# A change to a kernel

A Trainium2 kernel in Tile. Each change is traced through the code before it is run; then its result is given, and at the end why.

## The reference

~~~python
import jax, jax.numpy as jnp
from jax import lax
import numpy as np
D_MODEL = 1024
BATCH = 1
SEQ = 1024
DEPTH = 1
DEC_BATCH = 1
DEC_SEQ = 32
PAST_LEN = 1024
CHUNK = 64
GLA_HEADS = 4
GLA_DK = 128
GLA_DV = 256
GLA_KEY = GLA_HEADS * GLA_DK
GLA_VAL = GLA_HEADS * GLA_DV
GLA_RANK = 16
GLA_TAU = 16.0
CONV_DIM = D_MODEL
CONV_W = 3
D_FF = -(-8 * D_MODEL // (3 * 256)) * 256
N_MOD = 6
EPS = 1e-6
IN_SIZES = (GLA_KEY, GLA_KEY, GLA_VAL, GLA_VAL, GLA_RANK, CONV_DIM, CONV_DIM, CONV_DIM, D_MODEL, D_MODEL)
IN_DIM = sum(IN_SIZES)
kernel_name = 'streaming_gla_shortconv_hybrid'
def rmsnorm(x, g):
    xf = x.astype(jnp.float32)
    xf = xf * lax.rsqrt(jnp.mean(xf * xf, axis=-1, keepdims=True) + EPS)
    return (xf * g.astype(jnp.float32)).astype(x.dtype)
def gla_recurrence(q, k, v, la, S0):
    Bn, L = q.shape[0], q.shape[1]
    blk = min(CHUNK, L)
    n = L // blk
    def to_blocks(t):
        return jnp.moveaxis(t.reshape((Bn, n, blk) + t.shape[2:]), 1, 0)
    mask = jnp.tril(jnp.ones((blk, blk), bool))[None, :, :, None, None]
    def step(S, inp):
        qb, kb, vb, lb = inp
        bcum = jnp.cumsum(lb, axis=1)
        diff = bcum[:, :, None] - bcum[:, None]
        decay = jnp.exp(jnp.where(mask, diff, -jnp.inf))
        scores = jnp.einsum('bihd,bjhd,bijhd->bhij', qb, kb, decay)
        o = (jnp.einsum('bhij,bjhv->bihv', scores, vb)
             + jnp.einsum('bihd,bhdv->bihv', qb * jnp.exp(bcum), S))
        blast = bcum[:, -1]
        S = (jnp.exp(blast)[..., None] * S
             + jnp.einsum('bjhd,bjhv->bhdv', kb * jnp.exp(blast[:, None] - bcum), vb))
        return S, o
    S, o = lax.scan(step, S0, (to_blocks(q), to_blocks(k), to_blocks(v), to_blocks(la)))
    o = jnp.moveaxis(o, 0, 1).reshape(Bn, L, GLA_HEADS, GLA_DV)
    return S, o
def causal_conv(u, prev, conv_w, conv_b):
    L = u.shape[1]
    up = jnp.concatenate([prev.astype(u.dtype), u], axis=1)
    y = up[:, 0:L] * conv_w[0] + up[:, 1:L + 1] * conv_w[1] + up[:, 2:L + 2] * conv_w[2] + conv_b
    return y, up[:, L:]
def token_mixer(h, S0, conv_prev, w_in, w_alpha, b_alpha, gla_norm_g, w_gla_out, conv_w, conv_b, w_conv_out, w_o):
    Bn, L, _ = h.shape
    z = h @ w_in
    q, k, v, g, a, cb, cc, ch, ga, gb = jnp.split(z, list(np.cumsum(IN_SIZES)[:-1]), axis=-1)
    q = q.reshape(Bn, L, GLA_HEADS, GLA_DK).astype(jnp.float32) * (GLA_DK ** -0.5)
    k = k.reshape(Bn, L, GLA_HEADS, GLA_DK).astype(jnp.float32)
    v = v.reshape(Bn, L, GLA_HEADS, GLA_DV).astype(jnp.float32)
    la = jax.nn.log_sigmoid((a @ w_alpha + b_alpha).astype(jnp.float32)) / GLA_TAU
    la = la.reshape(Bn, L, GLA_HEADS, GLA_DK)
    S_new, o = gla_recurrence(q, k, v, la, S0.astype(jnp.float32))
    o = o * lax.rsqrt(jnp.mean(o * o, axis=-1, keepdims=True) + EPS) * gla_norm_g.astype(jnp.float32)
    o = o.reshape(Bn, L, GLA_VAL).astype(h.dtype) * jax.nn.silu(g)
    y_a = o @ w_gla_out
    conv, new_buf = causal_conv(cc * ch, conv_prev, conv_w, conv_b)
    y_b = (cb * conv) @ w_conv_out
    merged = jax.nn.sigmoid(ga) * y_a + jax.nn.sigmoid(gb) * y_b
    return merged @ w_o, S_new, new_buf
def layer(x, c, S0, conv_prev, p):
    (w_mod, b_mod, norm1_g, w_in, w_alpha, b_alpha, gla_norm_g, w_gla_out,
     conv_w, conv_b, w_conv_out, w_o, norm2_g, w_ffn_in, w_ffn_out) = p
    mod = (c @ w_mod + b_mod)[:, None, :]
    sh1, sc1, g1, sh2, sc2, g2 = jnp.split(mod, N_MOD, axis=-1)
    h = rmsnorm(x, norm1_g) * (1 + sc1) + sh1
    m, S_new, buf = token_mixer(h, S0, conv_prev, w_in, w_alpha, b_alpha, gla_norm_g, w_gla_out,
                                conv_w, conv_b, w_conv_out, w_o)
    x = x + g1 * m
    h = rmsnorm(x, norm2_g) * (1 + sc2) + sh2
    gt, upv = jnp.split(h @ w_ffn_in, 2, axis=-1)
    x = x + g2 * ((jax.nn.silu(gt) * upv) @ w_ffn_out)
    return x, S_new, buf
def setup_inputs(seed: int = 0) -> dict:
    key = jax.random.key(seed)
    ks = jax.random.split(key, 24)
    f32 = jnp.float32
    D = D_MODEL
    def nrm(k, shape, scale):
        return jax.random.normal(k, shape, f32) * scale
    return {
        'x_prompt': nrm(ks[0], (BATCH, SEQ, D), 1.0),
        'x_sample': nrm(ks[1], (DEC_BATCH, DEC_SEQ, D), 1.0),
        'c_prompt': nrm(ks[2], (BATCH, D), 1.0),
        'c_sample': nrm(ks[3], (DEC_BATCH, D), 1.0),
        'state_gla': nrm(ks[4], (DEPTH, DEC_BATCH, GLA_HEADS, GLA_DK, GLA_DV), 0.5),
        'cache_conv': nrm(ks[5], (DEPTH, DEC_BATCH, CONV_W - 1, CONV_DIM), 1.0),
        'w_mod': nrm(ks[6], (DEPTH, D, N_MOD * D), 0.5 * D ** -0.5),
        'b_mod': nrm(ks[7], (DEPTH, N_MOD * D), 0.02),
        'norm1_g': 1.0 + nrm(ks[8], (DEPTH, D), 0.02),
        'w_in': nrm(ks[9], (DEPTH, D, IN_DIM), D ** -0.5),
        'w_alpha': nrm(ks[10], (DEPTH, GLA_RANK, GLA_KEY), GLA_RANK ** -0.5),
        'b_alpha': nrm(ks[11], (DEPTH, GLA_KEY), 0.02),
        'gla_norm_g': 1.0 + nrm(ks[12], (DEPTH, GLA_DV), 0.02),
        'w_gla_out': nrm(ks[13], (DEPTH, GLA_VAL, D), GLA_VAL ** -0.5),
        'conv_w': nrm(ks[14], (DEPTH, CONV_W, CONV_DIM), CONV_W ** -0.5),
        'conv_b': nrm(ks[15], (DEPTH, CONV_DIM), 0.02),
        'w_conv_out': nrm(ks[16], (DEPTH, CONV_DIM, D), CONV_DIM ** -0.5),
        'w_o': nrm(ks[17], (DEPTH, D, D), D ** -0.5),
        'norm2_g': 1.0 + nrm(ks[18], (DEPTH, D), 0.02),
        'w_ffn_in': nrm(ks[19], (DEPTH, D, 2 * D_FF), D ** -0.5),
        'w_ffn_out': nrm(ks[20], (DEPTH, D_FF, D), D_FF ** -0.5),
        'norm_f_g': 1.0 + nrm(ks[21], (D,), 0.02),
    }
def reference(x_prompt, x_sample, c_prompt, c_sample, state_gla, cache_conv, w_mod, b_mod, norm1_g,
              w_in, w_alpha, b_alpha, gla_norm_g, w_gla_out, conv_w, conv_b, w_conv_out, w_o,
              norm2_g, w_ffn_in, w_ffn_out, norm_f_g):
    Bp = x_prompt.shape[0]
    yp, ys = x_prompt, x_sample
    sp_list, cp_list, ss_list, cs_list = [], [], [], []
    for l in range(DEPTH):
        p = (w_mod[l], b_mod[l], norm1_g[l], w_in[l], w_alpha[l], b_alpha[l], gla_norm_g[l],
             w_gla_out[l], conv_w[l], conv_b[l], w_conv_out[l], w_o[l], norm2_g[l],
             w_ffn_in[l], w_ffn_out[l])
        S0_p = jnp.zeros((Bp, GLA_HEADS, GLA_DK, GLA_DV), jnp.float32)
        buf0_p = jnp.zeros((Bp, CONV_W - 1, CONV_DIM), x_prompt.dtype)
        yp, sp, cp = layer(yp, c_prompt, S0_p, buf0_p, p)
        ys, ss, cs = layer(ys, c_sample, state_gla[l], cache_conv[l], p)
        sp_list.append(sp)
        cp_list.append(cp)
        ss_list.append(ss)
        cs_list.append(cs)
    y_prompt = rmsnorm(yp, norm_f_g)
    y_sample = rmsnorm(ys, norm_f_g)
    state_gla_p = jnp.stack(sp_list)
    cache_conv_p = jnp.stack(cp_list)
    state_gla_s = jnp.stack(ss_list)
    cache_conv_s = jnp.stack(cs_list)
    return (y_prompt, y_sample, state_gla_p, cache_conv_p, state_gla_s, cache_conv_s)
_drawn_inputs = setup_inputs
def setup_inputs(seed=0):
    import zlib
    import numpy as np
    out = dict(_drawn_inputs(seed))
    spreads = {}
    factors = {'b_alpha': 5.162, 'gla_norm_g': 8.0, 'conv_b': 8.0, 'norm2_g': 5.624, 'norm_f_g': 2.766}
    for name, (base, spread) in spreads.items():
        noise = np.random.default_rng([zlib.crc32(name.encode()), seed]).standard_normal(out[name].shape)
        drawn = base * np.exp(spread * noise) if base else spread * noise
        out[name] = __import__('jax').numpy.asarray(drawn.astype(out[name].dtype))
    for name, factor in factors.items():
        out[name] = (out[name] * factor).astype(out[name].dtype)
    return out
~~~

## The kernel

This version passes the check below. Parts that the changes do not touch are left out, as marked.

~~~python
from contextlib import ExitStack
import concourse.bass as bass
import concourse.tile as tile
from concourse import mybir
from concourse._compat import with_exitstack
F32 = mybir.dt.float32
F32R = mybir.dt.float32r
U8 = mybir.dt.uint8
AF = mybir.ActivationFunctionType
ALU = mybir.AluOpType
P = 128
D = 1024
KT = D // P
S = 1024
DS = 32
T = S + DS
NB = 3
BO = (0, 384, 768, T)
BW = 384
H = 4
DK = 128
DV = 256
RANK = 16
DFF = 2816
FT = DFF // P
EPS = 1e-6
QSCALE = DK ** -0.5
ITAU = 1.0 / 16.0
LEVELS = (64, 32, 16, 8, 4, 2, 1)
FC = 6
PARTS = (2, 2, 2, 2)
CW = 264
NCH = T // CW
NE = 7
NDT = 7
DVE_ADD = (5,)
KKB = 3
VSB = 1
EBB = 2
NRM = 5
DGL = 4
SSETS = 1
DTB = 1
ORDER2 = "p0 p1 p2 p3 p4 p5 p6 p7 s0 s1 w0 s2 s3 w1 s4 h0 h1 h2 s5 h3 s6 h4 s7 h5 h6 h7 c1".split()
W_LO = ('dve', 'pool')
W1_LO = ('pool', 'dve', 'pool', 'pool')
ORDER = "x0 w0 c0 m0 x1 c1 m1 x2 w1 x3 c2 m2 x4 w2 w3 g0 c4 c3 g1 x5 m3 m4 x6 x7 s0 s1 g2 g3 c5 m5 c7 c6 m6 g4 m7 g5 g6 g7".split()
Q0, K0, G0, CB0, CC0, CH0, GA0, GB0 = 0, 4, 8, 16, 24, 32, 40, 48
def blk(b):
    return slice(BO[b], BO[b + 1])
def wd(b):
    return BO[b + 1] - BO[b]
def ck(c):
    return slice(c * CW, (c + 1) * CW)
# ... lines 55 to 83 left out
):
    nc = tc.nc
    const = ctx.enter_context(tc.tile_pool(name="const", bufs=1))
    wp = ctx.enter_context(tc.tile_pool(name="wp", bufs=2))
    r1 = ctx.enter_context(tc.tile_pool(name="r1", bufs=16))
    psm = ctx.enter_context(tc.tile_pool(name="psm", bufs=4, space=bass.MemoryType.PSUM))
    psx = ctx.enter_context(tc.tile_pool(name="psx", bufs=4, space=bass.MemoryType.PSUM))
    dram = ctx.enter_context(tc.tile_pool(name="dram", bufs=1, space=bass.MemoryType.DRAM))
    def f(t):
        return t.bitcast(F32)
    q_d = dram.tile([P, H, T], F32, name="q_d")
    k_d = dram.tile([P, H, T], F32, name="k_d")
    b_d = dram.tile([P, H, T], F32, name="b_d")
    v_d = dram.tile([T, H * DV], F32, name="v_d")
    o_d = dram.tile([P, 2 * H, T], F32, name="o_d")
    c_d = [dram.tile([P, T], F32, name=f"c_d{j}") for j in range(KT)]
    mg_d = [dram.tile([P, T], F32, name=f"mg_d{j}") for j in range(KT)]
    sb_d = [dram.tile([P, T], F32, name=f"sb_d{j}") for j in range(KT)]
    ident = const.tile([P, P], F32, name="ident")
    ones = const.tile([P, P], F32, name="ones")
    masks = const.tile([P, 2 * len(LEVELS) + 1, P], U8, name="masks")
    epst = const.tile([P, 1], F32, name="epst")
    bmod = const.tile([P, 48], F32, name="bmod")
    ngs = const.tile([P, 3, KT], F32, name="ngs")
    glag = const.tile([P, 2], F32, name="glag")
    convp = const.tile([P, 4, KT], F32, name="convp")
    balpha = const.tile([P, H], F32, name="balpha")
    mods = const.tile([P, 2, 48], F32, name="mods")
    cco = const.tile([P, 2, KT, 2], F32, name="cco")
    nc.vector.memset(ones, 1.0)
    nc.vector.memset(epst, EPS)
    def mm(ps, lhsT, rhs, start, stop):
        nc.tensor.matmul(ps, lhsT, rhs, start=start, stop=stop)
    def split(raw, hi, lo, hi_eng="act", lo_eng="pool"):
        if hi_eng == "act":
            nc.scalar.copy(hi, raw)
        else:
            nc.vector.tensor_copy(hi, raw)
        if lo_eng == "pool":
            nc.gpsimd.tensor_tensor(lo, raw, f(hi), op=ALU.subtract)
        else:
            nc.vector.tensor_tensor(lo, raw, f(hi), op=ALU.subtract)
    uid = [0]
    def nm(s):
        uid[0] += 1
        return f"{s}_{uid[0]}"
    pin = [False]
    def load(dst, src):
        ins = nc.sync.dma_start(dst, src)
        if pin[0]:
            tc.keep_in_program_order(ins)
    def raw_half(n, w=P):
        return wp.tile([P, n, w], F32, tag="raw", name=nm("raw"), bufs=4)
    def load_w(ap, nk=KT, w=P, hi_eng="act", lo_eng="pool", hl=None):
        if hl is None:
            hi = wp.tile([P, nk, w], F32R, tag="whi", name=nm("whi"), bufs=3)
            lo = wp.tile([P, nk, w], F32R, tag="wlo", name=nm("wlo"), bufs=3)
        else:
            hi, lo = hl
        for k0, k1 in ((0, (nk + 1) // 2), ((nk + 1) // 2, nk)):
            raw = raw_half(k1 - k0, w)
            load(raw, ap[:, k0:k1, :])
            split(raw, hi[:, k0:k1, :], lo[:, k0:k1, :], hi_eng, lo_eng)
        return hi, lo
    def gemm_block(ps, w, act, b, ks):
        hi, lo = w
        n = len(ks)
        for i, k in enumerate(ks):
            ah, al = act[k]
            mm(ps[:, : wd(b)], hi[:, k, :], ah[:, blk(b)], i == 0, False)
            mm(ps[:, : wd(b)], hi[:, k, :], al[:, blk(b)], False, False)
            mm(ps[:, : wd(b)], lo[:, k, :], ah[:, blk(b)], False, i == n - 1)
    def gemm(w, act, evac, nk=KT, blocks=range(NB)):
        for b in blocks:
            ps = psm.tile([P, 512], F32, tag="m", name=nm("ps"))
            gemm_block(ps, w, act, b, list(range(nk)))
            evac(b, ps[:, : wd(b)])
    with tc.tile_pool(name="p1", bufs=1) as p1:
        SL = "s"
        NSL = 9
        cb = p1.tile([P, 2, D], F32, name="cb")
        b1 = const.tile([P, KT], F32, name="b1")
        am1 = const.tile([P, 2, KT], F32, name="am1")
        am2 = const.tile([P, 2, KT], F32, name="am2")
# ... lines 168 to 170 left out
        warm = p1.tile([P, 1], F32, name="warm")
        nc.scalar.activation(warm, epst, AF.Sqrt)
        nc.vector.tensor_scalar(b1, bmod[:, 8:16], 1.0, None, op0=ALU.add)
        def cond(s):
            if s:
                load(cb[:, s, :], c_row[:, s * D : (s + 1) * D].to_broadcast([P, D]))
                return
            crow = p1.tile([1, D], F32, tag="wm", name=nm("crow"), bufs=5)
            load(crow, c_row[:, s * D : (s + 1) * D])
            for i in range(2):
                ps = psm.tile([P, 512], F32, tag="m", name=nm("pscb"))
                mm(ps, ones[0:1, :], crow[:, i * 512 : (i + 1) * 512], True, True)
                nc.vector.tensor_copy(cb[:, s, i * 512 : (i + 1) * 512], ps)
        pin[0] = True
        cond(0)
        def mod_tile(j, s=None):
            wm = p1.tile([P, D], F32, tag="wm", name=nm("wm"), bufs=5)
            load(wm, w_modT[j])
            for st in (0, 1) if s is None else (s,):
                junk = p1.tile([P, D], F32, tag="junk", name=nm("junk"), bufs=1)
                nc.vector.tensor_tensor_reduce(
                    junk, wm, cb[:, st, :], 1.0, 0.0, ALU.mult, ALU.add, mods[:, st, j : j + 1]
                )
        def scale_col(k, s):
            mod_tile(8 + k, s)
            nc.vector.tensor_scalar(
                am1[:, s, k : k + 1], mods[:, s, 8 + k : 9 + k], b1[:, k : k + 1], ngs[:, 0, k : k + 1],
                op0=ALU.add, op1=ALU.mult,
            )
        def shift_col(k, s):
            mod_tile(k, s)
            nc.vector.tensor_tensor(mods[:, s, k : k + 1], mods[:, s, k : k + 1], bmod[:, k : k + 1], op=ALU.add)
        HW = BO[2]
        xs, sqs, xm, ws = [], [], [], []
        ssq0 = p1.tile([P, T], F32, tag="sq", name="ssq0", bufs=4)
        def load_x(k):
            x = p1.tile([P, T], F32, tag=SL, name=f"x{k}", bufs=NSL)
            load(x, xT[k])
            xs.append(x)
            if k == 0:
                nc.scalar.activation(ssq0, x, AF.Square)
                sqs.append(ssq0)
                return
            sq = p1.tile([P, T], F32, tag="sq", name=nm("sq"), bufs=4)
            nc.scalar.activation(sq, x, AF.Square)
            (nc.vector if k in DVE_ADD else nc.gpsimd).tensor_tensor(ssq0, ssq0, sq, op=ALU.add)
        def scaled(k):
            hi, lo = (r1.tile([P, HW], F32R, tag="r1", name=nm("xm")) for _ in range(2))
            nc.scalar.activation(hi, xs[k][:, :HW], AF.Copy, scale=am1[:, 0, k : k + 1])
            nc.vector.scalar_tensor_tensor(
                lo, xs[k][:, :HW], am1[:, 0, k : k + 1], f(hi), op0=ALU.mult, op1=ALU.subtract
            )
            xm.append((hi, lo))
        def kmajor(pss, w3, act, k):
            ah, al = act
            for (i, b), t in pss.items():
                hi, lo = w3[i]
                ps = t[:, : wd(b)]
                mm(ps, hi[:, k, :], ah[:, blk(b)], k == 0, False)
                mm(ps, hi[:, k, :], al[:, blk(b)], False, False)
                mm(ps, lo[:, k, :], ah[:, blk(b)], False, k == KT - 1)
        def banks(keys):
            return {(i, b): ((psm, psx)[b]).tile([P, 512], F32, tag="mx"[b], name=nm("psk")) for i, b in keys}
        msc = p1.tile([P, 9], F32, name="msc")
        nc.gpsimd.memset(msc, 1.0)
        rstds = []
        def sums():
            psq = psx.tile([P, 512], F32, tag="x", name="psq")
            for c in range(9):
                n = min(P, T - c * P)
                for i, sq in enumerate(sqs):
                    mm(psq[:n, c : c + 1], sq[:, c * P : c * P + n], ones[:, 0:1], i == 0, i == len(sqs) - 1)
            nc.scalar.activation(msc[:, 0:8], psq[:, 0:8], AF.Sqrt, bias=epst, scale=1.0 / D)
            nc.scalar.activation(msc[:DS, 8:9], psq[:DS, 8:9], AF.Sqrt, bias=epst[:DS], scale=1.0 / D)
            nc.vector.reciprocal(msc, msc)
        def spread():
            rstd = p1.tile([P, T], F32, tag="sq", name="rstd", bufs=4)
            rstds.append(rstd)
            for c0, c1 in ((0, 4), (4, 8), (8, 9)):
                psb = psx.tile([P, 512], F32, tag="x", name=nm("psb"))
                n = min(P, T - c0 * P)
                for c in range(c0, c1):
                    mm(psb[:, (c - c0) * P : (c - c0) * P + n], msc[:, c : c + 1].to_broadcast([P, P]), ident[:, :n], True, True)
                w = (c1 - c0 - 1) * P + n
                nc.scalar.copy(rstd[:, c0 * P : c0 * P + w], psb[:, :w])
        pss = banks(((0, 0), (0, 1), (1, 0), (1, 1), (2, 0), (2, 1), (3, 0)))
        for item in ORDER:
# ... lines 258 to 264 left out
            elif kind == "w":
                hl = [p1.tile([P, KT, P], F32R, name=nm("hl")) for _ in range(2)] if k == 3 else None
# ... lines 267 to 273 left out
        xsm = p1.tile([P, KT, DS], F32, name="xsm")
        hs = p1.tile([P, KT, 2, DS], F32R, name="hs")
        def modulate_sample(k):
            xr, (hi, lo) = xsm[:, k, :], h[k]
            bias, scale = mods[:, 1, k : k + 1], am1[:, 1, k : k + 1]
            nc.scalar.activation(hi[:, S:T], xr, AF.Identity, bias=bias, scale=scale)
            nc.scalar.activation(xr, xr, AF.Identity, bias=bias, scale=scale)
            nc.vector.tensor_tensor(lo[:, S:T], xr, f(hi[:, S:T]), op=ALU.subtract)
            nc.gpsimd.tensor_copy(hs[:, k, 0, :], f(hi[:, S:T]))
            nc.gpsimd.tensor_copy(hs[:, k, 1, :], f(lo[:, S:T]))
        stk = []
        for i in range(4):
            tag, bufs = ("sq", 4) if i < 3 else (SL, NSL)
            stk.append(p1.tile([P, T], F32, tag=tag, name=nm("st"), bufs=bufs))
# ... lines 288 to 290 left out
        for item in ORDER2:
# ... lines 292 to 300 left out
            else:
                hi, lo = (r1.tile([P, T + 2], F32R, tag="r1", name=nm("h")) for _ in range(2))
# ... lines 303 to 315 left out
        def evac_to(dst_d, hd, scale):
            st = p1.tile([P, T], F32, tag=SL, name=nm("st"), bufs=NSL)
            def ev(b, ps):
                nc.scalar.activation(st[:, blk(b)], ps, AF.Copy, scale=scale)
                if b == NB - 1:
                    nc.scalar.dma_start(dst_d[:, hd, :], st)
            return ev
        pss = banks(((0, 1), (1, 0), (1, 1), (2, 0), (2, 1)))
# ... lines 324 to 332 left out
        war = p1.tile([P, KT, RANK], F32, tag="wm", name="war", bufs=5)
        wa = p1.tile([P, KT, 6, RANK], F32R, name="wa")
# ... lines 335 to 339 left out
        alr = p1.tile([6 * RANK, H * DK], F32, tag="wm", name="alr", bufs=5)
        al = p1.tile([6 * RANK, H * DK], F32R, name="al")
# ... lines 342 to 353 left out
        A = p1.tile([6 * RANK, T], F32R, tag="sq", name="A", bufs=4)
        for b in range(NB):
# ... lines 356 to 358 left out
            ps = psm.tile([P, 512], F32, tag="m", name=nm("psa"))
# ... lines 360 to 369 left out
        for m0, m1 in ((0, 8), (8, 15)):
            mf = p1.tile([P, 8, P], F32, tag="wm", name=nm("mf"), bufs=5)
            nc.scalar.dma_start(mf[:, : m1 - m0, :], masks_in[:, m0:m1, :])
            nc.vector.tensor_copy(masks[:, m0:m1, :], mf[:, : m1 - m0, :])
        cm = p1.tile([P, T], F32, tag=SL, name="cm", bufs=NSL)
        nc.vector.memset(cm, 1.0)
        nc.vector.memset(cm[:, 0 : S + 1 : P], 0.0)
        def decay(hd):
            ta = p1.tile([P, T], F32, tag=SL, name=nm("ta"), bufs=NSL)
            tb = p1.tile([P, T], F32, tag=SL, name=nm("tb"), bufs=NSL)
            for b in range(NB):
                ps = psx.tile([P, 512], F32, tag="x", name=nm("psl"))
# ... lines 382 to 390 left out
            td = p1.tile([P, T], F32, tag=SL, name=nm("td"), bufs=NSL)
# ... lines 392 to 399 left out
        def some_mods(n):
            for _ in range(n):
                if later:
                    mod_tile(later.pop(0))
        def head_tail(i):
            hi, lo = load_w(w_in[K0 + i])
            st = stk[i]
            ps = psm.tile([P, 512], F32, tag="m", name=nm("ps"))
# ... lines 408 to 413 left out
            bc = p1.tile([P, 1], F32, tag="bc", name=nm("bc"), bufs=2)
# ... lines 415 to 419 left out
        def group_tail(i):
            gemm(load_w(w_in[Q0 + i]), h, evq[i], blocks=(2,))
        tails = [(group_tail, i) for i in range(2)] + [(head_tail, i) for i in range(4)]
        for hd in range(H):
            decay(hd)
            vw = []
            for half in range(2):
                hi = wp.tile([P, 4, DV], F32R, tag="whi", name=nm("vhi"), bufs=3)
                lo = wp.tile([P, 4, DV], F32R, tag="wlo", name=nm("vlo"), bufs=3)
# ... lines 429 to 433 left out
            for tt in range(9):
                n = P if tt < 8 else DS
                sl = slice(tt * P, tt * P + n)
                ps = psm.tile([P, 512], F32, tag="m", name=nm("psv"))
# ... lines 438 to 450 left out
                vst = p1.tile([P, DV], F32, tag="vst", name=nm("vst"), bufs=3)
# ... lines 452 to 470 left out
    with tc.tile_pool(name="gl", bufs=1) as gl:
        ones_r = gl.tile([P, P], F32R, name="ones_r")
        nc.vector.tensor_copy(ones_r, ones)
        def mview(mask_index, heads):
            return masks[:, mask_index : mask_index + 1, :].to_broadcast([P, heads, P])
        s_sb = []
        for i in range(SSETS):
            pr = []
            for ab in range(2):
                t = gl.tile([P, H, P], F32, name=f"s_sb{i}{ab}")
# ... lines 481 to 483 left out
        def gt(shape, tag, bufs, dt=F32):
            return gl.tile(shape, dt, tag=tag, name=nm(tag), bufs=bufs)
        def transpose_k(kk):
            pst = psx.tile([P, 512], F32, tag="x", name=nm("pst"))
            for hd in range(H):
                nc.tensor.transpose(pst[:, hd * P : (hd + 1) * P], kk[:, hd, :], ident)
            hi, lo = (gt([P, H, P], "kk", KKB, F32R) for _ in range(2))
            hf, lf = (t.rearrange("p h n -> p (h n)") for t in (hi, lo))
            nc.scalar.copy(hf, pst)
            nc.vector.tensor_tensor(lf, pst, f(hf), op=ALU.subtract)
            return hi, lo
        def split_v(v):
            hi, lo = gt([P, H * DV], "vhi", VSB, F32R), gt([P, H * DV], "vlo", VSB, F32R)
            split(v, hi, lo, "act", "pool")
            return hi, lo
        def state_update(old, decay, kt, v):
            new = gt([P, H, DV], "state", 1) if old is None else old
            (kh, kl), (vh, vl) = kt, v
            for hp in range(2):
                psn = psx.tile([P, 512], F32, tag="x", name=nm("psn"))
# ... lines 504 to 519 left out
        def norm_sq(psos, n):
            sq = [gt([P, 512], "nrm", NRM) for _ in range(2)]
            for hf in range(2):
                nc.scalar.activation(sq[hf][:, :n], psos[hf][:, :n], AF.Square)
            ms = sq[0][:, :n]
            nc.vector.tensor_tensor(ms, ms, sq[1][:, :n], op=ALU.add)
            hi, lo = (gt([P, 512], "nrm", NRM, F32R) for _ in range(2))
            nc.scalar.copy(hi[:, :n], ms)
            nc.gpsimd.tensor_tensor(lo[:, :n], ms, f(hi[:, :n]), op=ALU.subtract)
            return sq + [hi, lo]
        def norm_out(sq, psos, n, dsts):
            ms = sq[0][:, :n]
            pms = psx.tile([P, 512], F32, tag="x", name=nm("pms"))
# ... lines 533 to 552 left out
        def sample():
# ... lines 554 to 575 left out
                def v3(ap):
                    return ap.rearrange("p (n s) -> p n s", s=2 * m)
# ... lines 578 to 599 left out
            for w in (work[:3], work[3:]):
                yield 1
                for kk, qq, mi in w:
                    ps = psx.tile([P, 512], F32, tag="x", name=nm("pss"))
# ... lines 604 to 607 left out
            for hf in range(2):
                pso = psx.tile([P, 512], F32, tag="x", name=nm("psos"))
# ... lines 610 to 614 left out
            pst = psx.tile([P, 512], F32, tag="x", name=nm("psts"))
# ... lines 616 to 622 left out
            for hp in range(2):
                psn = psx.tile([P, 512], F32, tag="x", name=nm("psns"))
# ... lines 625 to 632 left out
        def load_pair(pr):
# ... lines 634 to 637 left out
            BB = gt([P, 2, H, P], "bb", 1)
# ... lines 639 to 656 left out
            def v3(ap):
                return ap.rearrange("p h (n s) -> p (h n) s", s=2 * m)
            def v4(ap):
                return ap.rearrange("p a h (n s) -> p (a h n) s", s=2 * m)
# ... lines 661 to 690 left out
        def prep_diag(pair, ab):
            Z0, Z1, _, _ = pair
            kk, qq = (Z0[:, 0], Z1[:, 1]) if ab == 0 else (Z1[:, 0], Z0[:, 1])
            prod = gt([P, 512], "nrm", NRM)
            hi, lo = (gt([P, 512], "nrm", NRM, F32R) for _ in range(2))
            nc.gpsimd.tensor_tensor(prod.rearrange("p (h n) -> p h n", h=H), kk, qq, op=ALU.mult)
            split(prod, hi, lo, "act", "pool")
            return hi, lo
        def out_chunk(v, sc, qs, state):
            psos = []
            for hf in range(2):
                pso = psx.tile([P, 512], F32, tag="x", name=nm("pso"))
                for hd in range(H):
                    po = pso[:, hd * P : (hd + 1) * P]
                    c0 = hd * DV + hf * P
                    mm(po, v[:, c0 : c0 + P], sc[:, hd, :], True, state is None)
                    if state is not None:
                        mm(po, state[:, hd, hf * P : (hf + 1) * P], qs[:, hd, :], False, True)
                psos.append(pso)
            return psos, norm_sq(psos, 512)
        def finish_chunk(psos, sq, t0):
            oT = gt([P, 2 * H, P], "oT", 1)
            norm_out(sq, psos, 512, [oT[:, hf : 2 * H : 2, :] for hf in range(2)])
            nc.scalar.dma_start(o_d[:, :, t0 : t0 + P], oT)
        def prompt():
# ... lines 716 to 719 left out
            for pr in range(npair):
                Z0, Z1, BB, vs = pair
                SS = s_sb[pr % SSETS]
                for li in range(len(LEVELS)):
# ... lines 724 to 727 left out
                    ps = psx.tile([P, 512], F32, tag="x", name=nm("pslv"))
# ... lines 729 to 737 left out
                for ab in range(2):
                    ps = psx.tile([P, 512], F32, tag="x", name=nm("psdg"))
# ... lines 740 to 757 left out
        UE = T + 4
        def csegs(b):
            out = []
            for lo in range(BO[b], BO[b + 1], P):
                hi = min(lo + P, BO[b + 1])
                def nat(t, o, lo=lo, hi=hi):
                    if lo >= S:
                        return t[:, lo + 2 + o : hi + 2 + o]
                    v = t[:, lo + o : hi + o]
                    return v[:, ::-1] if (lo // P) % 2 else v
                out.append((lo, hi, nat))
            return out
# ... lines 770 to 774 left out
                def ev_cc(b, ps, ccs=ccs):
                    nc.scalar.copy(ccs[:, blk(b)], ps)
                def ev_ch(b, ps, ccs=ccs, u=u):
                    for lo, hi, nat in csegs(b):
                        nc.vector.tensor_tensor(nat(u, 2), ps[:, lo - BO[b] : hi - BO[b]], ccs[:, lo:hi], op=ALU.mult)
# ... lines 780 to 793 left out
                def ev_cb(b, ps, acc=acc, j=j, ccs=ccs):
                    for lo, hi, nat in csegs(b):
                        nc.vector.tensor_tensor(ccs[:, lo:hi], ps[:, lo - BO[b] : hi - BO[b]], nat(acc, 0), op=ALU.mult)
                    if b == NB - 1:
                        nc.scalar.dma_start(c_d[j], ccs[:, :T])
                yield from gemm_steps(load_w(w_in[CB0 + j]), h, ev_cb)
        def gemm_steps(w, act, evac):
            for b in range(NB):
                gemm(w, act, evac, blocks=(b,))
                yield 1
        def gla():
            yield from sample()
            yield from prompt()
# ... lines 807 to 812 left out
    r2 = ctx.enter_context(tc.tile_pool(name="r2", bufs=1))
    def big(i):
        tag, bufs = ("a", 12) if i < 12 else ("x", 8)
        return r2.tile([P, T], F32R, tag=tag, name=nm("g"), bufs=bufs)
    cpair = []
    with tc.tile_pool(name="t3", bufs=1) as t3:
        def bt(b, tag, bufs=2):
            return t3.tile([P, BW], F32, tag=tag, name=nm(tag), bufs=bufs)[:, : wd(b)]
# ... lines 821 to 824 left out
            def ev_g(b, ps, j=j, hi=hi, lo=lo):
                o = bt(b, "o")
                nc.sync.dma_start(o, o_d[:, j, blk(b)])
                sg = bt(b, "t")
                nc.scalar.activation(sg, ps, AF.Silu)
                nc.vector.tensor_tensor(sg, sg, o, op=ALU.mult)
                split(sg, hi[:, blk(b)], lo[:, blk(b)], "act", "dve")
            gemm(load_w(w_in[G0 + j]), h, ev_g)
        for j in range(KT):
            wa, wb = load_w(w_in[GA0 + j]), load_w(w_gla_out[j])
            for b in range(NB):
                psa = psm.tile([P, 512], F32, tag="m", name=nm("ps"))
# ... lines 837 to 839 left out
                psb = psm.tile([P, 512], F32, tag="m", name=nm("ps"))
# ... lines 841 to 844 left out
            def ev_gb(b, ps, j=j):
                sb = bt(b, "sa")
                nc.scalar.activation(sb, ps, AF.Sigmoid)
                nc.scalar.dma_start(sb_d[j][:, blk(b)], sb)
# ... lines 849 to 855 left out
    t4 = ctx.enter_context(tc.tile_pool(name="t4", bufs=1, reuse_waits="tile"))
    def td(dt=F32):
        return t4.tile([P, 2 * CW], dt, tag="d", name=nm("d"), bufs=NDT)
    def te(dt=F32):
        return t4.tile([P, CW], dt, tag="e", name=nm("e"), bufs=NE)
    def gemm_cols(ps, w, act, ks):
        hi, lo = w
        n = len(ks)
        for i, k in enumerate(ks):
            ah, al = act(k)
            mm(ps, hi[:, k, :], ah, i == 0, False)
            mm(ps, hi[:, k, :], al, False, False)
            mm(ps, lo[:, k, :], ah, False, i == n - 1)
    def psc():
        return psm.tile([P, 512], F32, tag="m", name=nm("ps"))[:, :CW]
    mp = [
        [tuple(r1.tile([P, 4, CW], F32R, tag="r1", name=nm("mp")) for _ in range(2)) for _ in range(2)]
# ... lines 873 to 886 left out
    x1_d = [dram.tile([P, T], F32, name=f"x1_d{j}") for j in range(KT)]
    ssq = [None] * NCH
    ops = [[None] * 7 for _ in range(2)]
    WQ = (CW + 2, CW)
    def segments(c0, c1):
        return [(lo, hi, s) for lo, hi, s in ((c0, min(c1, S), 0), (max(c0, S), c1, 1)) if lo < hi]
    x1c = {}
    def out_proj(j, w, c, first):
        x1 = te()
        x1c[j, c] = x1
        nc.sync.dma_start(x1, xT[j][:, ck(c)])
        ps = psc()
# ... lines 899 to 905 left out
        if first:
            ssq[c] = te()
            nc.scalar.activation(ssq[c], x1, AF.Square)
        else:
            q2 = te()
            nc.scalar.activation(q2, x1, AF.Square)
            nc.gpsimd.tensor_tensor(ssq[c], ssq[c], q2, op=ALU.add)
    def inv_rms(ssqs, n, r):
        ps = psx.tile([P, 512], F32, tag="x", name=nm("pss"))
        for i, part in enumerate(ssqs):
            mm(ps[:, :n], ones, part, i == 0, i == len(ssqs) - 1)
        nc.scalar.activation(r, ps[:, :n], AF.Sqrt, bias=epst, scale=1.0 / D)
        nc.vector.reciprocal(r, r)
        return r
    B11, B21, B22, T4, T1, T2, T3 = range(7)
    def make_ops(q):
        n = 0
        for i in (B11, B21, T2, T3, T1, B22, T4):
            ops[q][i] = []
            for _ in range(2):
                sh = [P, 4, WQ[q]]
                if q == 0 and n < 12:
                    t = r2.tile(sh, F32R, tag="a", name=nm("op"), bufs=12)
                elif q == 0 or n < 6:
                    t = r2.tile(sh, F32R, tag="x", name=nm("op"), bufs=8)
                else:
                    t = r1.tile(sh, F32R, tag="r1", name=nm("op"))
                ops[q][i].append(t)
                n += 1
    def put(q, i, ks, cols, src, lo_eng=None):
        hi, lo = (t[:, ks, cols] for t in ops[q][i])
        nc.scalar.copy(hi, src)
        (lo_eng or nc.vector).tensor_tensor(lo, src, f(hi), op=ALU.subtract)
    def seven(q, ks, cols, b11, b12, b21, b22, t1, t2, t3_, t4_):
        put(q, B11, ks, cols, b11)
# ... lines 941 to 956 left out
    def raw_op(j, c):
        q, e, r, k = c // 2, c % 2, j // 4, j % 4
        if (q, r, k) not in raws:
            raws[q, r, k] = td()
        t = raws[q, r, k][:, e * CW : (e + 1) * CW]
        x1 = x1c.pop((j, c))
        for lo, hi, s in segments(c * CW, (c + 1) * CW):
            sl = slice(lo - c * CW, hi - c * CW)
            nc.vector.tensor_scalar(t[:, sl], x1[:, sl], am2[:, s, j : j + 1], None, op0=ALU.mult)
    def prep(q, k):
        ra, rb = raws.pop((q, 0, k)), raws.pop((q, 1, k))
        ta, tb = td(), td()
        yield from seven(
            q, k, slice(0, CW), ra[:, :CW], ra[:, CW:], rb[:, :CW], rb[:, CW:],
            ta[:, :CW], ta[:, CW:], tb[:, :CW], tb[:, CW:],
        )
    def prep_shift():
        t = td().rearrange("p (i k n) -> p i k n", i=8, n=2)[:, :, :4, :]
        def quarter(r, s):
            return sh2[s][:, 4 * r : 4 * r + 4].rearrange("p (k n) -> p k n", n=1).to_broadcast([P, 4, 2])
        b = [quarter(r, s) for r in range(2) for s in range(2)]
        yield from seven(0, slice(0, 4), slice(CW, CW + 2), *b, *(t[:, i] for i in range(4)))
    pend = []
    def some_prep(n):
        while pend and n > 0:
            if next(pend[0], 0) == 0:
                pend.pop(0)
            n -= 1
    def out_pass(q):
        cs = (2 * q, 2 * q + 1)
        for j in (0, 4, 1, 5, 2, 6, 3, 7):
            w = load_w(w_o[j])
            for c in cs:
                out_proj(j, w, c, j == 0)
                raw_op(j, c)
                some_prep(2)
            if j >= 4:
                pend.append(prep(q, j - 4))
# ... lines 995 to 997 left out
    rs = r1.tile([P, T], F32, tag="r1", name="rs")
# ... lines 999 to 1005 left out
    a_d = [dram.tile([P, T], F32, name=f"a_d{i}") for i in range(FT)]
    gran = [0]
    def granule(src, lo_eng):
        gran[0] += 1
        tag = ("whi", "wlo")[gran[0] % 2]
        t = wp.tile([P, KT, P], F32R, tag=tag, name=nm("wg"), bufs=3)
        hi, lo = t[:, :4, :], t[:, 4:, :]
        nc.scalar.copy(hi, src)
        lo_eng.tensor_tensor(lo, src, f(hi), op=ALU.subtract)
        return hi, lo
    def product(ps, w, b, first):
        (wh, wl), (bh, bl) = w, b
        for k in range(4):
            for i, (l, r) in enumerate(((wh, bh), (wh, bl), (wl, bh))):
                nc.tensor.matmul(
                    ps, l[:, k, :], r[:, k, :], start=first and k == 0 and i == 0,
                    stop=k == 3 and i == 2, skip_group_check=True,
                )
    def ffn_pair(fi):
# ... lines 1025 to 1029 left out
        X = [psm.tile([P, 512], F32, tag="m", name=nm("psX"))[:, :n] for n in WQ]
        V = [psx.tile([P, 512], F32, tag="x", name=nm("psV"))[:, :n] for n in WQ]
        W = [psx.tile([P, 512], F32, tag="x", name=nm("psW"))[:, :n] for n in WQ]
        C = slice(0, CW)
        bz = t4.tile([P, 7], F32, tag="bz", name=nm("bz"), bufs=3)
        au = r1.tile([P, T], F32, tag="r1", name=nm("au"))
# ... lines 1036 to 1038 left out
        def wsum(name, x, y, op):
            t = td()[:, : 4 * P].rearrange("p (k n) -> p k n", k=4)
            nc.vector.tensor_tensor(t, x, y, op=op)
            sums[name] = t
            return t
        def hold(dst, q, i):
            nc.scalar.copy(dst, X[q][:, C])
            if q == 0:
                nc.vector.tensor_copy(bz[:, i : i + 1], X[q][:, CW : CW + 1])
        def times_r(dst, src, c):
            nc.vector.tensor_tensor(dst, src, rs[:, ck(c)], op=ALU.mult)
        def bias(c, up):
            return [(slice(lo - c * CW, hi - c * CW), bz[:, 2 * up + s : 2 * up + s + 1])
                    for lo, hi, s in segments(c * CW, (c + 1) * CW)]
        def silu(t, c):
            for sl, bc in bias(c, 0):
                nc.scalar.activation(t[:, sl], t[:, sl], AF.Silu, bias=bc)
        def gate(t, g, c):
            for sl, bc in bias(c, 1):
                nc.vector.scalar_tensor_tensor(t[:, sl], t[:, sl], bc, g[:, sl], op0=ALU.add, op1=ALU.mult)
        def add_to(t, ps, q, i, j):
            nc.vector.tensor_tensor(t, ps[:, C], t, op=ALU.add)
            if q == 0:
                nc.vector.tensor_tensor(bz[:, i : i + 1], ps[:, CW : CW + 1], bz[:, j : j + 1], op=ALU.add)
        def first(q):
            p1[q] = te()
            hold(p1[q], q, 4)
        def second(q):
            add_to(p1[q], W[q], q, 0, 4)
            times_r(p1[q], p1[q], 2 * q)
            silu(p1[q], 2 * q)
        def third(q):
            hold(a[q][:, C], q, 5)
        def fifth(q):
            hold(a[q][:, CW:], q, 6)
            add_to(a[q][:, CW:], V[q], q, 3, 6)
            times_r(a[q][:, CW:], a[q][:, CW:], 2 * q + 1)
        def sixth(q):
            g2[q] = te()
            if q == 0:
                nc.vector.tensor_copy(bz[:, 1:2], X[q][:, CW : CW + 1])
            times_r(g2[q], X[q][:, C], 2 * q + 1)
            silu(g2[q], 2 * q + 1)
        def seventh(q):
            add_to(a[q][:, C], V[q], q, 2, 5)
            times_r(a[q][:, C], a[q][:, C], 2 * q)
            gate(a[q][:, C], p1[q], 2 * q)
            gate(a[q][:, CW:], g2[q], 2 * q + 1)
            if fi < FC:
                nc.scalar.dma_start(a_d[fi][:, 2 * q * CW : 2 * (q + 1) * CW], a[q])
        steps = [
            (lambda: x11, nc.vector, X, B11, True, first),
            (lambda: x12, nc.gpsimd, W, B21, True, second),
            (lambda: wsum("s2", wsum("s1", x21, x22, ALU.add), x11, ALU.subtract), nc.vector, X, T2, False, third),
            (lambda: wsum("s3", x11, x21, ALU.subtract), nc.vector, V, T3, True, None),
            (lambda: sums["s1"], nc.vector, X, T1, False, fifth),
            (lambda: wsum("s4", x12, sums["s2"], ALU.subtract), nc.vector, X, B22, False, sixth),
            (lambda: x22, nc.gpsimd, V, T4, False, seventh),
        ]
        def run(step, w, q):
            _, _, dst, i, start, after = step
            product(dst[q], w, ops[q][i], start)
            if after is not None:
                after(q)
            if q:
                some_prep(1)
        ahead = 6 if fi == 0 else 0
        ws = [granule(st[0](), st[1]) for st in steps[:ahead]]
        for q in range(2):
# ... lines 1108 to 1115 left out
    op_d = [dram.tile([P, 7, 2, 2 * CW], F32, name=f"op_d{i}") for i in range(NP2)]
    ORDER7 = (B11, B21, T2, T3, T1, B22, T4)
    def prep2(i, a1, a2):
# ... lines 1119 to 1121 left out
        def put2(n, src):
            t = r1.tile([P, 2, 2, CW], F32R, tag="r1", name=nm("st"))
            nc.scalar.copy(t[:, 0], src)
            nc.vector.tensor_tensor(t[:, 1], src, f(t[:, 0]), op=ALU.subtract)
            nc.scalar.dma_start(op_d[i][:, n], f(t).rearrange("p h q n -> p h (q n)"))
        def sub(x, y):
            t = td().rearrange("p (q n) -> p q n", q=2)
            nc.gpsimd.tensor_tensor(t, x, y, op=ALU.subtract)
            return t
        for _ in range(4):
# ... lines 1132 to 1152 left out
    for fi in range(FT):
        au = ffn_pair(fi)
        if fi >= FC:
            if held_a is None:
                held_a = au
            else:
                pend.append(prep2((fi - FC) // 2, held_a, au))
                held_a = None
    def unit(tag, shape, dt=F32R):
        if tag == "r1":
            return r1.tile(shape, dt, tag="r1", name=nm("a"))
        return r2.tile(shape, dt, tag="a", name=nm("a"), bufs=12)
    ap = []
    cw = {j: load_w(w_ffn_out[j, :, :FC, :], nk=FC) for j in range(2)}
    for i in range(FC):
        raw = unit("a", [P, T], F32)
        nc.sync.dma_start(raw, a_d[i])
        hi, lo = unit("a", [P, T]), unit("r1", [P, T])
        split(raw, hi, lo, "act", "dve" if i % 2 else "pool")
        ap.append((hi, lo))
    def axpy(j, c0, n, ps):
        for lo, hi, s in segments(c0, c0 + n):
            xv = x1[j][:, lo:hi]
            nc.vector.scalar_tensor_tensor(
                xv, ps[:, lo - c0 : hi - c0], g2c[s][:, j : j + 1], xv, op0=ALU.mult, op1=ALU.add
            )
    TAGS = ("r1", "a") * 6 + ("r1", "r1")
    def load_ops(p0, n, res):
        i = 0
        for o in ORDER7:
            for k in range(n):
                t = unit(TAGS[i], [P, 2, 2 * CW])
                load(f(t), op_d[p0 + k][:, o])
                res[o][k] = t
                i += 1
                yield 1
    def some_loads(n):
        while loads and n > 0:
            if next(loads[0], 0) == 0:
                loads.pop(0)
            n -= 1
    def out_raws(j, f0, n):
        x = []
        for jj in (j, j + 4):
            raw = raw_half(2 * n)
            load(raw, w_ffn_out[jj, :, f0 : f0 + 2 * n, :])
            x += [raw.rearrange("p (k e) c -> p k e c", e=2)[:, :, e, :] for e in range(2)]
        return x
    x1 = [None] * KT
    def load_x1(j):
        x1[j] = r2.tile([P, T], F32, tag="x", name=nm("x1"), bufs=8)
        load(x1[j], x1_d[j])
    pin[0] = True
    load_x1(0)
    opers = [[[None] * n for _ in range(7)] for n in PARTS]
# ... lines 1208 to 1214 left out
        gemm(cw.pop(j), ap, lambda b, ps, j=j: axpy(j, BO[b], wd(b), ps), nk=FC)
        if j > 1:
            some_prep(3)
    def out_granules(x, n, place):
        x11, x12, x21, x22 = x
        def wsum(a, b, op):
            t = td()[:, : n * P].rearrange("p (k c) -> p k c", k=n)
            nc.vector.tensor_tensor(t, a, b, op=op)
            return t
        def gr(src):
            t = place(n)
            hi, lo = t[:, 0], t[:, 1]
            nc.scalar.copy(hi, src)
            nc.gpsimd.tensor_tensor(lo, src, f(hi), op=ALU.subtract)
            return hi, lo
        yield B11, gr(x11)
        yield B21, gr(x12)
        s1 = wsum(x21, x22, ALU.add)
        s2 = wsum(s1, x11, ALU.subtract)
        yield T2, gr(s2)
# ... lines 1235 to 1238 left out
    def wplace(n):
        gran[0] += 1
        t = wp.tile([P, KT, P], F32R, tag=("whi", "wlo")[gran[0] % 2], name=nm("wg"), bufs=3)
        return t[:, : 2 * n, :].rearrange("p (h k) c -> p h k c", h=2)
    def product2(ps, w, o, q, n, first):
        c = slice(q * CW, (q + 1) * CW)
        for k in range(n):
            for i, (l, r) in enumerate(((0, 0), (0, 1), (1, 0))):
                nc.tensor.matmul(
                    ps, w[l][:, k, :], o[k][:, r, c], start=first and k == 0 and i == 0,
                    stop=k == n - 1 and i == 2, skip_group_check=True,
                )
    PLAN = {
        B11: (0, True, (0, 0)), B21: (2, True, (0, 0)), T2: (0, False, (4, 0)), T3: (1, True, (4, 1)),
        T1: (0, False, (4, 1)), B22: (0, False, (0, 1)), T4: (1, False, (4, 0)),
    }
    def out_pairs(jqs, grs, o, n):
        ps = [
            (
                psm.tile([P, 512], F32, tag="m", name=nm("psX"))[:, :CW],
                psx.tile([P, 512], F32, tag="x", name=nm("psV"))[:, :CW],
                psx.tile([P, 512], F32, tag="x", name=nm("psW"))[:, :CW],
# ... lines 1261 to 1263 left out
        for gs in zip(*grs):
            for (j, q), banks_, (i, g) in zip(jqs, ps, gs):
# ... lines 1266 to 1268 left out
                some_prep(1)
    ssq2 = [None] * 2
    ssq_last = []
    def sq_acc(j, q, apart):
        q2 = td()
        nc.scalar.activation(q2, x1[j][:, 2 * q * CW : 2 * (q + 1) * CW], AF.Square)
        if apart:
            ssq_last.append(q2)
        elif ssq2[q] is None:
            ssq2[q] = q2
        else:
            nc.gpsimd.tensor_tensor(ssq2[q], ssq2[q], q2, op=ALU.add)
    def finish(q):
        n = 2 * CW
        c = slice(q * n, (q + 1) * n)
        r = td()
        for e in range(2):
            ps = psx.tile([P, 512], F32, tag="x", name=nm("pss"))[:, :CW]
            parts = [ssq2[q]] + ssq_last
            for i, t in enumerate(parts):
                mm(ps, ones, t[:, e * CW : (e + 1) * CW], i == 0, i == len(parts) - 1)
            nc.scalar.activation(r[:, e * CW : (e + 1) * CW], ps, AF.Sqrt, bias=epst, scale=1.0 / D)
            yield 1
        m = n if q else CW // 2
        for i in range(0, n, m):
            nc.vector.reciprocal(r[:, i : i + m], r[:, i : i + m])
            yield 1
        for g in ((0, 4), (1, 5), (2, 6), (3, 7)):
            yt = r1.tile([P, T], F32, tag="r1", name=nm("yt"))
            for i, j in enumerate(g):
                xv, yv = x1[j][:, c], yt[:, i * n : (i + 1) * n]
                eng = nc.gpsimd if not q or j in (4, 6, 7) else nc.vector
                eng.tensor_tensor(yv, xv, r, op=ALU.mult)
                nc.sync.dma_start(y_out[j, :, c], yv)
                yield 1
    turns = [(p, j) for p in range(len(PARTS)) for j in range(4)]
    raws_of = {}
    def ahead(i):
        if i < len(turns):
            p, j = turns[i]
            raws_of[p, j] = out_raws(j, FC + 2 * sum(PARTS[:p]), PARTS[p])
# ... lines 1310 to 1313 left out
    for part, n in enumerate(PARTS):
        last = part == len(PARTS) - 1
        o = opers[part]
        if not last:
            loads.append(load_ops(p0 + n, PARTS[part + 1], opers[part + 1]))
            for j in range(4):
# ... lines 1320 to 1323 left out
        else:
            slots = []
            def place(n):
                if not slots:
                    t = unit(TAGS[place.n % 14], [P, 2, 2, n, P])
                    place.n += 1
                    slots.extend([t[:, 1], t[:, 0]])
                return slots.pop()
            place.n = 0
            kept = [[] for _ in range(4)]
            def keep(j):
                for g in out_granules(raws_of[part, j], n, place):
                    kept[j].append(g)
                    yield g
            for q in range(2):
                for j in (0, 2):
                    g = kept[j : j + 2] if q else [keep(j), keep(j + 1)]
                    out_pairs(((j, q), (j + 1, q)), g, o, n)
                    if q == 0:
                        for e in (2, 3):
                            ahead(4 * part + j + e)
                    for jj in (j, j + 4, j + 1, j + 5):
                        sq_acc(jj, q, q == 1 and j == 2)
                        xv = x1[jj][:, 2 * q * CW : 2 * (q + 1) * CW]
                        nc.scalar.activation(xv, xv, AF.Copy, scale=ngs[:, 2, jj : jj + 1])
# ... lines 1349 to 1351 left out
def kernel(**inputs):
# ... lines 1353 to 1356 left out
    def c(a):
        return np.ascontiguousarray(a)
    def pack(w):
        k, n = w.shape
        return c(w.reshape(k // P, P, n // P, P).transpose(2, 1, 0, 3))
    def cols(v):
        return c(v.reshape(-1, P).T)
# ... lines 1364 to 1371 left out
    pos = np.arange(P)
    masks = np.zeros((P, 2 * len(LEVELS) + 1, P), np.float32)
    for li, m in enumerate(LEVELS):
        same = (pos[:, None] // (2 * m)) == (pos[None, :] // (2 * m))
        left = (pos // m) % 2 == 0
# ... lines 1377 to 1379 left out
    arrays = {
# ... lines 1381 to 1388 left out
        "w_alpha": c(np.tile(g["w_alpha"][0], (6, 1))),
# ... lines 1390 to 1400 left out
        "w_ffn_out": pack(g["w_ffn_out"][0]),
        "ident": np.eye(P, dtype=np.float32),
        "masks": masks,
    }
    outs = {"y": (KT, P, T), "sp": (H, DK, DV), "ss": (H, DK, DV), "cc": (P, 2 * KT * 2)}
    nc = _bacc.Bacc("TRN2", target_bir_lowering=False, num_devices=1)
    args = [
        nc.dram_tensor("in_" + n, t.shape, mybir.dt.from_np(t.dtype), kind="ExternalInput").ap()
        for n, t in arrays.items()
    ]
    args += [nc.dram_tensor("out_" + n, s, F32, kind="ExternalOutput").ap() for n, s in outs.items()]
    with tile.TileContext(nc, schedule_with_timeline_sim=True) as tc:
        hybrid_trunk(tc, *args)
    r = run_bass_kernel_spmd(nc, [{"in_" + n: t for n, t in arrays.items()}], core_ids=[0]).results[0]
# ... lines 1415 to 1425 left out
~~~

## The check

Each version is built for the chip and then run in the instruction-level simulator with its race detector on. The run must end, and the outputs must be finite and agree with the reference within bounds. A version can fail by a data race, a semaphore race, a deadlock, NaN or inf, wrong values, a read of memory that it has not written, or a refusal by the build. The simulator fills memory that was never written with NaN and refuses most reads of bytes that still belong to an earlier tile. Tile gives a tile its slot at its first write; tiles of one tag take their slots in the order in which the code first writes them, while other ready work may be reordered; a deadlock over slots is found when the kernel is built. The race detector takes semaphore waits and drains, with what follows from them, as order. Queue order serves between TensorE's matmuls and transposes, except in the row-tile case below; on another engine it does not order a compute instruction's write after an earlier compute instruction's read, whatever the distance. It also counts as data races, when nothing orders them, two engines on one PSUM bank and 32-partition quadrant, reads included; two matmuls from different row tiles of one tiling mode into one bank and quadrant; and two Pool instructions in which different Q7 cores both read or both write the same 16 partitions, the cores being counted from each operand's start partition. A wait on an engine's compute instruction covers its earlier compute instructions. Most reads of SBUF or PSUM bytes last written under another tensor's name are refused, padding included.

## Change 1, to the kernel above

~~~diff
--- before.py
+++ after.py
@@ -1277,21 +1277,30 @@
         elif ssq2[q] is None:
             ssq2[q] = q2
         else:
-            nc.gpsimd.tensor_tensor(ssq2[q], ssq2[q], q2, op=ALU.add)
+            (nc.vector if q else nc.gpsimd).tensor_tensor(ssq2[q], ssq2[q], q2, op=ALU.add)
     def finish(q):
         n = 2 * CW
         c = slice(q * n, (q + 1) * n)
         r = td()
+        ps = psx.tile([P, 512], F32, tag="x", name=nm("pss"))
+        parts = [ssq2[q]] + ssq_last
+        for i, t in enumerate(parts):
+            for c6 in range(6):
+                nc.tensor.matmul(
+                    ps[:88, c6 : c6 + 1], t[:, c6 * 88 : (c6 + 1) * 88], ones[:, 0:1], start=i == 0,
+                    stop=i == len(parts) - 1, skip_group_check=True,
+                )
+        yield 1
+        rc = t4.tile([P, 6], F32, tag="rc", name=nm("rc"), bufs=2)[:88]
+        nc.scalar.activation(rc, ps[:88, :6], AF.Sqrt, bias=epst[:88], scale=1.0 / D)
+        nc.vector.reciprocal(rc, rc)
+        yield 1
         for e in range(2):
-            ps = psx.tile([P, 512], F32, tag="x", name=nm("pss"))[:, :CW]
-            parts = [ssq2[q]] + ssq_last
-            for i, t in enumerate(parts):
-                mm(ps, ones, t[:, e * CW : (e + 1) * CW], i == 0, i == len(parts) - 1)
-            nc.scalar.activation(r[:, e * CW : (e + 1) * CW], ps, AF.Sqrt, bias=epst, scale=1.0 / D)
-            yield 1
-        m = n if q else CW // 2
-        for i in range(0, n, m):
-            nc.vector.reciprocal(r[:, i : i + m], r[:, i : i + m])
+            ps = psx.tile([P, 512], F32, tag="x", name=nm("psb"))
+            for c6 in range(3 * e, 3 * e + 3):
+                at = (c6 - 3 * e) * 88
+                mm(ps[:, at : at + 88], rc[:, c6 : c6 + 1].to_broadcast([88, P]), ident[:88, :88], True, True)
+            nc.scalar.copy(r[:, e * CW : (e + 1) * CW], ps[:, :CW])
             yield 1
         for g in ((0, 4), (1, 5), (2, 6), (3, 7)):
             yt = r1.tile([P, T], F32, tag="r1", name=nm("yt"))
@@ -1299,7 +1308,7 @@
                 xv, yv = x1[j][:, c], yt[:, i * n : (i + 1) * n]
                 eng = nc.gpsimd if not q or j in (4, 6, 7) else nc.vector
                 eng.tensor_tensor(yv, xv, r, op=ALU.mult)
-                nc.sync.dma_start(y_out[j, :, c], yv)
+                (nc.scalar if q and eng is nc.gpsimd else nc.sync).dma_start(y_out[j, :, c], yv)
                 yield 1
     turns = [(p, j) for p in range(len(PARTS)) for j in range(4)]
     raws_of = {}
~~~

### Trace

**Step 1. The hunks in order.**
- `sq_acc`: for q=1 the running add into `ssq2[1]` moves from Pool to VectorE. It uses the `td()` tiles, tag "d".
- `finish`, first part: one psx bank `ps` now takes six one-column sums in `ps[:88, 0:6]`, with `parts` as the outer loop and `c6` as the inner loop. A new tile `rc` (pool t4, tag "rc", [P,6], two buffers, cut to 88 partitions) takes the square root and the reciprocal.
- `finish`, second part: for each e, a psx bank takes three matmuls of 88 columns that spread `rc` over 128 partitions, and a ScalarE copy writes 264 columns of `r`.
- Output: for q=1 the Pool products leave through the scalar DMA queue.

**Step 2. The add on VectorE.** Does another engine touch `ssq2[1]` without order? The operands are F32 `td()` tiles of 528 columns in SBUF. ScalarE writes `q2` by `nc.scalar.activation(q2, ...)`, VectorE adds, and TensorE reads in `finish`. Each of these is a tile access, and Tile emits a semaphore for each such dependence. The in-place elementwise add has the same start and step on both sides. This place closes on the tracked accesses.

**Step 3. Shapes of the sums.** `c6 * 88` gives 0, 88, 176, 264, 352, 440, and the last slice ends at 528 = 2·264, the width of a `td()` tile. The stationary operand is [128, 88] and the moving operand is `ones[:, 0:1]`, [128, 1]. The product is [88, 1] into `ps[:88, c6:c6+1]`. Both operands are F32 in SBUF and the output is F32 in PSUM, inside one bank. `ones` was filled by `nc.vector.memset(ones, 1.0)`. All operands start at partition 0, so one row tile serves all of them.

**Step 4. How many parts.** `parts = [ssq2[q]] + ssq_last`. In the last part the loop calls `sq_acc(jj, q, q == 1 and j == 2)`. For q=0, and for q=1 with j=0, `apart` is False, so the squares go into `ssq2[q]`. For q=1 with j=2, four calls (jj = 2, 6, 3, 7) append to `ssq_last`. `finish(1)` needs all eight row tiles for its sum, which makes `parts` five long: `ssq2[1]` covers jj = 0, 4, 1, 5, and four separate tiles cover jj = 2, 6, 3, 7. The call of `finish` stands in left-out lines. A correct sum for q=1 nevertheless needs those five, because nothing printed merges `ssq_last` into `ssq2[1]`.

**Step 5. The start flags, run by hand for q=1.** The question is whether six open sums in one bank survive each other's `start=i == 0`. The PSUM page of the Trainium skill states that a first matmul clears the written-bits over the whole 2 KiB bank on every quadrant that it writes, while leaving the data, and that a later matmul without the flag overwrites where the bit is clear. All six outputs lie in the same bank and on the same quadrants, partitions 0 to 87.

- i=0, c6=0: the bits are cleared, column 0 gets the `ssq2[1]` sum, and the bit of column 0 is set.
- i=0, c6=1: the bits of the bank are cleared, that of column 0 included. Column 1 is written and its bit set.
- i=0, c6=5: the bits are cleared again. Column 5 is written and its bit is the only one set. The data in columns 0 to 4 is intact, but their bits are clear.
- i=1, c6=0: `start` is False and the bit is clear, so `ssq_last[0]` overwrites the `ssq2[1]` sum and sets the bit.
- i=1, c6=1 to 4: the same happens, with an overwrite each time.
- i=1, c6=5: the bit is set, so it adds.
- i=2, 3, 4: all bits are set, so every column adds.

At the end column 5 holds all eight terms. Columns 0 to 4 hold only jj = 2, 6, 3, 7, half of the feature dimension. `skip_group_check=True` is passed on these matmuls, so the simulator's group check is not asked to object. TensorE matmuls complete in program order, so no schedule that keeps the written order avoids this. The older `sums()` differs: there `c` is outer and `i` is inner, so each group closes before the next one clears its bits.

**Step 6. What reaches the output.** Tokens 528 to 967 (columns 0 to 4 of q=1) get a mean square of about half the true one. After `nc.scalar.activation(rc, ..., AF.Sqrt, ...)` and the reciprocal, the scale is about √2 too large. `eng.tensor_tensor(yv, xv, r, op=ALU.mult)` carries that into `y_out` for 440 of 1056 tokens, 24 prompt blocks' worth of no small error but roughly 40 percent each. The values stay finite and positive under the root, since each sum still holds four tiles of squares and `EPS` is added.

A correction to the wording just above: "24 prompt blocks" has no basis; the count is simply 440 tokens, all of them prompt tokens since 967 < 1024.

**Step 7. q=0.** Here `parts` holds one element if the generator starts before `ssq_last` is filled. Then each column is written once with `start` True, a clear touches only bits, and the data is right. If it starts later the sum would be wrong on other grounds; the call is in left-out lines, and the verdict does not need it.

**Step 8. `rc` and the spread.** `rc` is first written by the activation on all [88, 6], inverted in place, then read as `rc[:, c6 : c6 + 1].to_broadcast([88, P])` (K=88, M=128) against `ident[:88, :88]`. Output column n is `rc[n, c6]`, the right token. The offsets are 0, 88, 176, and 264 columns are written before the copy reads `ps[:, :CW]`. Each of these groups is a single matmul with start and stop, so cleared bits do no harm. The tile adds 24 bytes of data per buffer, a small growth.

**Step 9. Slots.** `finish` now takes three psx banks in sequence where it took two. Each is read once by ScalarE and then released. For tag "d" at q=1, the long-lived tiles are r of q=0, `ssq2[1]`, four of `ssq_last`, and r of q=1: seven, against NDT = 7, and r of q=1 is now first written after the sums have read `parts`. No cycle shows in the printed lines.

**Step 10. The DMA queue.** `nc.scalar.dma_start(y_out[j, :, c], yv)` reads a Pool-written slice that Tile tracks, and its destination is disjoint for each j. Changing the queue leaves the dependence on `yv` in place.

**Step 11. Forecast.** One fault stands out, and it is met on every schedule: the interleaved starts of Step 5 drop the `ssq2[1]` contribution from five of the six columns when q=1. No refusal, race or unwritten read was found before it. The run is expected to end with finite outputs and with `y` about 1.4 times too large on tokens 528 to 967, outside any reasonable bound.

Verdict before the run: it gives wrong values (chance of passing: 4 in 100).

### Result

The version gave wrong values.

~~~text
output 0 (1, 1024, 1024): relative error 2.837e-01 (under 2e-2 is asked for); farthest at (0, 954, 554): 42.202728271484375 for 27.967376708984375
output 1 (1, 32, 1024): relative error 5.690e-06 (under 2e-2 is asked for); farthest at (0, 30, 13): 5.1378936767578125 for 5.137727737426758
output 2 (1, 1, 4, 128, 256): relative error 2.853e-06 (under 2e-2 is asked for); farthest at (0, 0, 3, 116, 167): 31.7015380859375 for 31.70170783996582
output 3 (1, 1, 2, 1024): relative error 8.666e-07 (under 2e-2 is asked for); farthest at (0, 0, 0, 826): -14.270354270935059 for -14.270366668701172
output 4 (1, 1, 4, 128, 256): relative error 5.352e-06 (under 2e-2 is asked for); farthest at (0, 0, 0, 20, 180): -23.588336944580078 for -23.588529586791992
output 5 (1, 1, 2, 1024): relative error 6.719e-06 (under 2e-2 is asked for); farthest at (0, 0, 0, 58): -8.627326011657715 for -8.627409934997559
~~~

## Trying a fix

Step 5 found it: `i` outside `c6` lets each `start=i == 0` clear the open columns' bits. Output 0 alone fails, at 2.837e-01; token 954 lies in `finish(1)`'s column 4, and 42.2027/27.9674 is about 1.51. Each column's group must close before the next starts.

~~~diff
--- before.py
+++ after.py
@@ -1285,10 +1285,7 @@
         ps = psx.tile([P, 512], F32, tag="x", name=nm("pss"))
         parts = [ssq2[q]] + ssq_last
-        for i, t in enumerate(parts):
-            for c6 in range(6):
-                nc.tensor.matmul(
-                    ps[:88, c6 : c6 + 1], t[:, c6 * 88 : (c6 + 1) * 88], ones[:, 0:1], start=i == 0,
-                    stop=i == len(parts) - 1, skip_group_check=True,
-                )
+        for c6 in range(6):
+            for i, t in enumerate(parts):
+                mm(ps[:88, c6 : c6 + 1], t[:, c6 * 88 : (c6 + 1) * 88], ones[:, 0:1], i == 0, i == len(parts) - 1)
         yield 1
         rc = t4.tile([P, 6], F32, tag="rc", name=nm("rc"), bufs=2)[:88]
~~~

With `c6` outside, all five parts of a column are added before the next start clears bits, and the finished data stays, as in `sums()`. The same matmuls run, and no tile or bank is added. Using `mm` puts the group check back in force; the groups are now sequential, so it should hold. The remaining risk is a changed schedule that brings out a race or a slot deadlock, which is small. Chance of passing: 95 in 100.

The patched version passed the check.

The run confirms that the loop order was the fault: with each column's sum closed before the next start, the check passes, though the patched version was not run on a chip. It cures the fault and keeps the change's column sums, spread, VectorE add and scalar queue. It gives up only `skip_group_check=True` here. The printed lines show no other place to mend. No run tested the other hunks alone, so none is proven separately.

## Why change 1 failed

The deciding rule is on the PSUM page of the Trainium skill: a first matmul clears written-bits over the bank on its quadrants, so none may be issued there while another sum still has matmuls to add. Closing each column first, which the try says must be done, is one way. The page also allows open sums in disjoint columns if only the first matmul issued in the bank and quadrants carries the flag: here `start` would be true for `i == 0` and `c6 == 0` alone, and the other columns would find clear bits and overwrite. That form was not run. Before the change each `e` had its own bank and one full-width sum. A chip would be harmed too: the page measured this overwrite on trn2, without an error raised. This kernel on a chip is not run.

The trace in hindsight. Step 5 decided it, and its account agrees with the code, the page and both runs.

Recounted: 6·88 = 528; `parts` is 1 + 4 = 5; five damaged columns are 440 positions, 528 to 967.

Steps 6 and 11 call these "tokens 528 to 967". That rests on left-out packing. `csegs` reads odd 128-blocks reversed, so if x is stored likewise the tokens are 528 to 895 and 952 to 1023, again 440. Token 954 fits column 4 both ways, at position 954 or 965.

Output 1, whose 32 columns lie in column 5, is right at 5.690e-06, which supports Step 5's exception and Step 8's spread. Step 7 rests on the left-out call of `finish`. Steps 9 and 10 met no reported failure in either run.

To carry over. When several sums over more than one matmul share a PSUM bank and quadrant, check that no `start` is issued there while a sum still has matmuls to add: it clears that sum's bits, and the sum's next accumulate overwrites.
